# A change to a kernel

A Trainium2 kernel in Tile. Each change is traced through the code before it is run; then its result is given, and at the end why.

## The inputs

From the reference program:

~~~python
D_MODEL = 1024
BATCH = 1
SEQ = 1024
DEPTH = 2
CHUNK = 64
N_EVEN = (DEPTH + 1) // 2
N_ODD = DEPTH // 2
EPS = 1e-6
LRU_WIDTH = D_MODEL // 2
LRU_HEADS = 8
LRU_HEAD_DIM = LRU_WIDTH // LRU_HEADS
LRU_CONV = 4
LRU_C = 8.0
SCONV_WIDTH = D_MODEL // 2
SCONV_K = 3
EVEN_IN = 2 * LRU_WIDTH + 3 * SCONV_WIDTH
SPLIT_EVEN = (LRU_WIDTH, 2 * LRU_WIDTH, 2 * LRU_WIDTH + SCONV_WIDTH, 2 * LRU_WIDTH + 2 * SCONV_WIDTH)
EVEN_MIX = LRU_WIDTH + SCONV_WIDTH
POOL_WIDTH = D_MODEL // 2
POOL_WINDOWS = (2, 4, 8, 16)
POOL_GROUPS = len(POOL_WINDOWS)
POOL_GROUP = POOL_WIDTH // POOL_GROUPS
HGRN_WIDTH = D_MODEL // 2
HGRN_HEADS = 4
HGRN_DK = HGRN_WIDTH // HGRN_HEADS
HGRN_DV = HGRN_WIDTH // HGRN_HEADS
ODD_IN = POOL_WIDTH + 4 * HGRN_WIDTH
SPLIT_ODD = (POOL_WIDTH, POOL_WIDTH + HGRN_WIDTH, POOL_WIDTH + 2 * HGRN_WIDTH, POOL_WIDTH + 3 * HGRN_WIDTH)
ODD_MIX = POOL_WIDTH + HGRN_WIDTH
FFN_DIM = 256 * ((8 * D_MODEL // 3 + 255) // 256)
FFN_K = 3
~~~

The reference program's inputs, by name, type and shape:

~~~text
x: float32 [1, 1024, 1024]
g_mix: float32 [2, 1024]
g_ffn: float32 [2, 1024]
g_final: float32 [1024]
w_in_even: float32 [1, 1024, 2560]
w_out_even: float32 [1, 1024, 1024]
lru_conv_w: float32 [1, 4, 512]
lru_conv_b: float32 [1, 512]
lru_wa: float32 [1, 8, 64, 64]
lru_ba: float32 [1, 512]
lru_wi: float32 [1, 8, 64, 64]
lru_bi: float32 [1, 512]
lru_lambda: float32 [1, 512]
sconv_w: float32 [1, 3, 512]
w_in_odd: float32 [1, 1024, 2560]
w_out_odd: float32 [1, 1024, 1024]
pool_w: float32 [1, 4, 128, 128]
pool_scale: float32 [1, 512]
hgrn_lb_logits: float32 [1, 512]
hgrn_norm_g: float32 [1, 512]
ffn_w_up: float32 [2, 1024, 2816]
ffn_w_gate: float32 [2, 1024, 2816]
ffn_conv_w: float32 [2, 3, 2816]
ffn_conv_b: float32 [2, 2816]
ffn_w_down: float32 [2, 2816, 1024]
~~~

## The kernel

This version passes the check below.

~~~python
from contextlib import ExitStack, nullcontext
import numpy as np
import concourse.bass as bass
import concourse.tile as tile
from concourse import mybir
from concourse.masks import make_identity
from concourse._compat import with_exitstack
F32 = mybir.dt.float32
F32R = mybir.dt.float32r
U8 = mybir.dt.uint8
AF = mybir.ActivationFunctionType
ALU = mybir.AluOpType
P = 128
S = 1024
D = 1024
KT = D // P
FFN = 2816
NF = FFN // P
EPS = 1e-6
WIN = (2, 4, 8, 16)
LEVELS = (1, 2, 4, 8, 16, 32, 64)
CHUNKS = ((11, 11), (9, 9))
KODD = (3, 4, 5, 6, 2, 1, 0, 7)
NEVEN = tuple(t for i in range(4) for t in (i, 4 + i)) + tuple(t for i in range(4) for t in (8 + i, 16 + i, 12 + i))
ORDER = "H0 f2 g0 q1 O0 H1 q3 g1 q2 H2 f3 g2 O1 g3 H3 u2 O2 u3 P2 P3 u1 O3 P1 u0"
YAT = (3, 4, 7, 8)
_PCOLS = [
    ("g_mix", 16), ("g_ffn", 16), ("g_final", 8),
    ("lru_conv_w", 16), ("lru_conv_b", 4), ("lru_ba", 4), ("lru_bi", 4), ("lru_lambda", 4),
    ("sconv_w", 12), ("pool_scale", 4), ("hgrn_lb_logits", 4), ("hgrn_norm_g", 4),
    ("ffn_conv_w", 2 * 3 * NF), ("ffn_conv_b", 2 * NF),
]
PCOL = {}
_o = 0
for _n, _w in _PCOLS:
    PCOL[_n] = _o
    _o += _w
NPC = _o
@with_exitstack
def trunk_kernel(ctx, tc, xT, wie, wout, wio, wv, wug, wdn, wgate, wpool, params, masks, pinv, yT):
    nc = tc.nc
    cpool = ctx.enter_context(tc.tile_pool(name="cpool", bufs=1))
    rawp = ctx.enter_context(tc.tile_pool(name="rawp", bufs=3))
    whp = ctx.enter_context(tc.tile_pool(name="whp", bufs=5))
    qp = ctx.enter_context(tc.tile_pool(name="qp", bufs=41))
    pm = ctx.enter_context(tc.tile_pool(name="pm", bufs=3, space=bass.MemoryType.PSUM))
    pa = ctx.enter_context(tc.tile_pool(name="pa", bufs=2, space=bass.MemoryType.PSUM))
    dp = ctx.enter_context(tc.tile_pool(name="dp", bufs=1, space=bass.MemoryType.DRAM))
    V, A, G, T = nc.vector, nc.scalar, nc.gpsimd, nc.tensor
    prm = cpool.tile([P, NPC], F32, name="prm")
    nc.sync.dma_start(prm, params)
    def pc(name, i):
        c = PCOL[name] + i
        return prm[:, c:c + 1]
    def pcs(name, n):
        c = PCOL[name]
        return prm[:, c:c + n]
    ident = cpool.tile([P, P], F32, name="ident")
    make_identity(nc, ident)
    ones = cpool.tile([P, P], F32, name="ones")
    V.memset(ones, 1.0)
    ones_r = cpool.tile([P, P], F32R, name="ones_r")
    V.tensor_copy(ones_r, ones)
    warm = cpool.tile([P, 8], F32, name="warm")
    A.activation(warm, ones[:, :8], AF.Copy)
    wps = pa.tile([P, 4, P], F32, tag="aux", name="wps")
    for j in range(16):
        T.matmul(wps[:, j % 4, :], ones, ones, start=True, stop=True)
    V.tensor_copy(warm, wps[:, 0, :8])
    mhalf = cpool.tile([P, 8], F32, name="mhalf")
    V.memset(mhalf, -0.5)
    msk = cpool.tile([P, 15, P], U8, name="msk")
    xsp = dp.tile([D, S], F32, name="xsp")
    cnt = [0]
    def uid(s):
        cnt[0] += 1
        return f"{s}_{cnt[0]}"
    def wtile(s):
        return qp.tile([P, S], F32, tag="q", name=uid(s))
    class Halves:
        def __init__(self, s):
            self.t = [qp.tile([P, S], F32R, tag="q", name=uid(s)) for _ in range(2)]
        def __getitem__(self, key):
            p, a, c = key
            return self.t[a][p, c]
    def hltile(s):
        return Halves(s)
    def optile(s):
        return qp.tile([P, 2, 512], F32R, tag="q", name=uid(s))
    def split(dst, src, gcol=None):
        if gcol is None:
            A.activation(dst[:, 0, :], src, AF.Copy)
            V.tensor_tensor(dst[:, 1, :], src, dst[:, 0, :].bitcast(F32), ALU.subtract)
        else:
            A.activation(dst[:, 0, :], src, AF.Identity, scale=gcol)
            V.scalar_tensor_tensor(dst[:, 1, :], src, gcol, dst[:, 0, :].bitcast(F32), ALU.mult, ALU.subtract)
    def split2(dst, sl, src):
        A.activation(dst[:, 0, sl], src, AF.Copy)
        V.tensor_tensor(dst[:, 1, sl], src, dst[:, 0, sl].bitcast(F32), ALU.subtract)
    def rawtile():
        return rawp.tile([P, S], F32, tag="raw", name=uid("raw"))
    def wunit(src, cols):
        raw = rawtile()
        nc.sync.dma_start(raw[:, :cols], src)
        wt = whp.tile([P, 2, 512], F32R, tag="wh", name=uid("wh"))
        split(wt[:, :, :cols], raw[:, :cols])
        return wt
    def block(ws, rhs, parts, evac, prep=None, hooks=None, late=False):
        ps = {}
        nk = sum(parts)
        bounds = []
        k0 = 0
        for pt in parts:
            bounds.append((k0, k0 + pt))
            k0 += pt
        for bi, (k0, k1) in enumerate(bounds):
            if prep is not None:
                for k in range(k0, k1):
                    prep(k)
            for i, w in enumerate(ws):
                if k0 == 0:
                    ps[i] = pm.tile([P, 2, 512], F32, tag="ps", name=uid("ps"))
                if hooks and (bi, i) in hooks:
                    hooks[bi, i]()
                wt = wunit(w[:, k0 * P:k1 * P], (k1 - k0) * P)
                for n in range(2):
                    for k in range(k0, k1):
                        c = slice((k - k0) * P, (k - k0 + 1) * P)
                        for a, b in ((0, 0), (0, 1), (1, 0)):
                            T.matmul(ps[i][:, n, :], wt[:, a, c], rhs[k][:, b, n * 512:(n + 1) * 512],
                                     start=(k == 0 and a == 0 and b == 0), stop=(k == nk - 1 and a == 1))
                if k1 == nk and not late:
                    evac(i, ps[i].rearrange("p a b -> p (a b)"))
        if late:
            for i in range(len(ws)):
                evac(i, ps[i].rearrange("p a b -> p (a b)"))
    def stat_add(ss, i, x):
        if i == 0:
            A.activation(ss[:, :S], x[:, :S], AF.Square)
        else:
            sq = wtile("sq")
            A.activation(sq[:, :S], x[:, :S], AF.Square)
            V.tensor_tensor(ss[:, :S], ss[:, :S], sq[:, :S], ALU.add)
    def norm_cols(ss):
        ms = cpool.tile([P, 8], F32, tag="ms", bufs=2, name=uid("ms"))
        for hf in range(2):
            pt = pa.tile([P, 4, P], F32, tag="aux", name=uid("pst"))
            for j in range(4):
                c = (hf * 4 + j) * P
                T.matmul(pt[:, j, :], ss[:, c:c + P], ones, start=True, stop=True)
            V.tensor_scalar(ms[:, hf * 4:hf * 4 + 4], pt[:, :, 0], 1.0 / D, EPS, ALU.mult, ALU.add)
        rc = cpool.tile([P, 8], F32, tag="rc", bufs=2, name=uid("rc"))
        G.tensor_tensor(rc, ms, mhalf, ALU.pow)
        return rc
    def norm_bcast(rc):
        dg = wtile("dg")
        V.tensor_tensor(dg[:, :S].rearrange("p (a b) -> p a b", b=P), ident[:, None, :].broadcast_to((P, 8, P)),
                        rc[:, :, None].broadcast_to((P, 8, P)), ALU.mult)
        dh = hltile("dh")
        split(dh, dg[:, :S])
        rb = cpool.tile([P, S], F32, tag="rb", name=uid("rb"))
        for hf in range(2):
            sl = slice(hf * 512, hf * 512 + 512)
            pb = pa.tile([P, 512], F32, tag="aux", name=uid("psb"))
            for b in range(2):
                T.matmul(pb, ones_r, dh[:, b, sl], start=(b == 0), stop=(b == 1))
            A.activation(rb[:, sl], pb, AF.Copy)
        return rb
    def load_x(src, i):
        t = wtile("x")
        nc.sync.dma_start(t[:, :S], src[i * P:(i + 1) * P, :])
        return t
    def col4(s):
        return cpool.tile([P, 4], F32, name=s)
    def small_tables():
        lam = pcs("lru_lambda", 4)
        ab, nab, e, den, s1, s2, acc, cc, ncc = (col4(n) for n in
                                               ("ab", "nab", "e1", "den", "s1", "s2", "acc", "cc", "ncc"))
        ec = col4("ec")
        V.memset(ec, float(np.e))
        V.scalar_tensor_tensor(ab, lam, -1.0, lam, ALU.mult, ALU.max)
        V.tensor_scalar(nab, ab, -1.0, 0.0, ALU.mult, ALU.add)
        G.tensor_tensor(e, ec, nab, ALU.pow)
        V.tensor_scalar(den, e, 1.0, 2.0, ALU.mult, ALU.add)
        V.reciprocal(den, den)
        V.tensor_tensor(s1, e, den, ALU.mult)
        V.tensor_tensor(s2, s1, s1, ALU.mult)
        V.memset(acc, 1.0 / 17.0)
        for d in (15, 13, 11, 9, 7, 5, 3, 1):
            V.tensor_tensor(acc, acc, s2, ALU.mult)
            V.tensor_scalar(acc, acc, 1.0, 1.0 / d, ALU.mult, ALU.add)
        V.tensor_tensor(acc, acc, s1, ALU.mult)
        V.tensor_scalar(den, lam, -1.0, 0.0, ALU.mult, ALU.max)
        V.scalar_tensor_tensor(acc, acc, 2.0, den, ALU.mult, ALU.add)
        V.tensor_scalar(cc, acc, 8.0, 0.0, ALU.mult, ALU.add)
        V.tensor_scalar(ncc, acc, -8.0, 0.0, ALU.mult, ALU.add)
        lg = pcs("hgrn_lb_logits", 4)
        d0, pe, pr, lb, ol = (col4(n) for n in ("d0", "pe", "pr", "lb", "ol"))
        V.tensor_tensor(d0, lg, lg, ALU.subtract)
        A.activation(pe, d0, AF.Exp)
        V.reciprocal(pr, pe)
        V.tensor_tensor(pr, pr, pe, ALU.mult)
        V.tensor_tensor(lb, pr, pr, ALU.subtract)
        V.tensor_scalar(ol, lb, -1.0, 1.0, ALU.mult, ALU.add)
        return cc, ncc, lb, ol
    def op(ops, pr, j, src, gcol=None):
        ops[pr, j] = optile("op")
        split(ops[pr, j], src, gcol)
    def build_lo(ops, j, lo, g):
        ta = wtile("ta")
        b12, n1 = ta[:, 0:512], ta[:, 512:S]
        op(ops, 1, j, lo[:, 0:512], g)
        A.activation(b12, lo[:, 512:S], AF.Copy, scale=g)
        V.scalar_tensor_tensor(n1, lo[:, 0:512], g, b12, ALU.mult, ALU.subtract)
        op(ops, 5, j, n1, -1.0)
        return b12, n1
    def build_hi(ops, j, lo_, hi, g2):
        b12, n1 = lo_
        x21, x22 = hi[:, 0:512], hi[:, 512:S]
        tb = wtile("tb")
        t2, t3 = tb[:, 0:512], tb[:, 512:S]
        stt = V.scalar_tensor_tensor
        def s6():
            stt(t2, x22, g2, n1, ALU.mult, ALU.add)
            op(ops, 6, j, t2)
        def s3():
            op(ops, 3, j, x22, g2)
        def s7():
            stt(t3, x22, g2, b12, ALU.mult, ALU.subtract)
            op(ops, 7, j, t3)
        def s2():
            op(ops, 2, j, x21, g2)
        def s4():
            stt(t3, x21, g2, t2, ALU.mult, ALU.subtract)
            op(ops, 4, j, t3)
        return [s6, s3, s7, s2, s4]
    def quad(w1, w2, np_, ops, fin, hooks=None):
        c = np_ * P
        raws = []
        early = tc.high_priority(offset=120) if hooks else nullcontext()
        with early:
            for w in (w1, w2):
                raw = rawtile()
                nc.sync.dma_start(raw[:, :2 * c], w)
                raws += [raw[:, 0:c], raw[:, c:2 * c]]
            a11, a12, a21, a22 = raws
            sa, sb = wtile("sa"), wtile("sb")
            s1, s3, s2, s4 = sa[:, 0:c], sa[:, 512:512 + c], sb[:, 0:c], sb[:, 512:512 + c]
            G.tensor_tensor(s1, a21, a22, ALU.add)
            G.tensor_tensor(s3, a11, a21, ALU.subtract)
            G.tensor_tensor(s2, a22, s3, ALU.subtract)
            G.tensor_tensor(s4, a12, s2, ALU.subtract)
        X = pa.tile([P, 512], F32, tag="aux", name=uid("X"))
        ZY = pm.tile([P, 2, 512], F32, tag="ps", name=uid("ZY"))
        Z, Y = ZY[:, 0, :], ZY[:, 1, :]
        r1, g = wtile("r1"), wtile("g")
        def mm(pr, src, bank, first):
            if hooks and pr in hooks:
                hooks[pr]()
            with tc.high_priority(offset=60) if hooks else nullcontext():
                wt = whp.tile([P, 2, 512], F32R, tag="wh", name=uid("wh"))
                split(wt[:, :, :c], src)
            for j in range(np_):
                for a, b in ((0, 0), (0, 1), (1, 0)):
                    T.matmul(bank, wt[:, a, j * P:j * P + P], ops[pr, j][:, b, :],
                             start=(first and j == 0 and a == 0 and b == 0), stop=(j == np_ - 1 and a == 1),
                             skip_group_check=not first)
        mm(1, a11, X, True)
        A.activation(r1[:, 0:512], X, AF.Copy)
        mm(5, s1, Y, True)
        A.activation(g[:, 0:512], Y, AF.Copy)
        mm(6, s2, X, False)
        A.activation(r1[:, 512:S], X, AF.Copy)
        mm(3, s4, Y, False)
        mm(7, s3, X, False)
        V.tensor_tensor(g[:, 512:S], X, g[:, 0:512], ALU.add)
        mm(2, a12, Z, True)
        V.tensor_tensor(r1, ZY.rearrange("p a b -> p (a b)"), r1, ALU.add)
        mm(4, a22, X, False)
        fin(r1, X, g)
    class Entry:
        def __init__(self, l):
            self.l, self.n, self.x, self.lo, self.ops = l, 0, {}, {}, {}
            self.ss = wtile("ss")
            self.store = [dp.tile([P, S], F32, tag=f"xsd{l}_{n}", name=f"xsd{l}_{n}") for n in range(8)]
        def done(self, n, x):
            nc.sync.dma_start(self.store[n], x)
            self.x[n] = x
            j = n % 4
            g = pc("g_ffn", 8 * self.l + n)
            if n < 4:
                self.lo[n] = build_lo(self.ops, n, x, g)
                self.stat(x)
                return
            steps = build_hi(self.ops, j, self.lo[j], x, g)
            if j == 3:
                self.rest = steps
                return
            for st in steps:
                st()
            self.stat(x)
        def stat(self, x):
            stat_add(self.ss, self.n, x)
            self.n += 1
    def ffn(l, ops, xsd, rb, hooks, last):
        asp = [dp.tile([P, S], F32, tag=f"asp{l}_{f}", name=f"asp{l}_{f}") for f in range(NF)]
        xs = [None] * 8
        def up_gate(f):
            def fin(u, X, g):
                r = rb()
                V.tensor_tensor(u, u, r, ALU.mult)
                V.tensor_tensor(g[:, 0:512], X, r[:, 0:512], ALU.mult)
                V.tensor_tensor(g[:, 512:S], g[:, 512:S], r[:, 512:S], ALU.mult)
                c = wtile("c")
                base = (l * 3) * NF + f
                A.activation(c, u, AF.Identity, scale=pc("ffn_conv_w", base + 2 * NF))
                for d in (2, 1):
                    V.scalar_tensor_tensor(c[:, d:S], u[:, 0:S - d], pc("ffn_conv_w", base + (2 - d) * NF), c[:, d:S],
                                           ALU.mult, ALU.add)
                A.activation(c, c, AF.Gelu_apprx_tanh, bias=pc("ffn_conv_b", l * NF + f))
                V.tensor_tensor(c, c, g, ALU.mult)
                nc.sync.dma_start(asp[f], c)
            quad(wug[l, 0, f], wug[l, 1, f], 4, ops, fin, hooks if f == 0 else None)
        for f in range(NF):
            up_gate(f)
        def load(src, s):
            t = wtile(s)
            nc.sync.dma_start(t, src)
            return t
        def halves(f):
            y = hltile("a")
            split(y, load(asp[f], "al"))
            return y
        f0 = 0
        for nk in CHUNKS[l]:
            ys = [halves(f) for f in range(f0, f0 + nk)]
            cols = slice(f0 * P, (f0 + nk) * P)
            parts = [4] * (nk // 4) + ([nk % 4] if nk % 4 else [])
            for ns in ((0, 4, 1), (5,), (2,), (6,), (3,), (7,)):
                if f0 == 0:
                    for n in ns:
                        xs[n] = load(xsd[n], "x")
                def dacc(i, ps):
                    x = xs[ns[i]]
                    V.tensor_tensor(x, x, ps, ALU.add)
                block([wdn[l, n][:, cols] for n in ns], ys, parts, dacc)
            f0 += nk
        if last:
            wfin = [wdn[l, n][:, f0 * P:NF * P] for n in range(8)]
            final_down(xs, [halves(f) for f in range(f0, NF)], wfin, [down_weights(wfin, 0)])
        return xs
    def down_weights(ws, n2):
        t = hltile("wd")
        for j in range(2):
            w = ws[2 * n2 + j]
            raw = rawtile()
            nc.sync.dma_start(raw[:, :w.shape[1]], w)
            split2(t, slice(j * 512, j * 512 + w.shape[1]), raw[:, :w.shape[1]])
        return t
    def final_down(xs, ys, ws, wts):
        nk = len(ys)
        wts += [down_weights(ws, n2) for n2 in (1, 2, 3)]
        chunks = ((0, 512), (512, 256), (768, 256))
        st = {}
        def mms(ps, n, ks, sl):
            for k in ks:
                o = (n % 2) * 512 + k * P
                for a, b in ((0, 0), (0, 1), (1, 0)):
                    T.matmul(ps, wts[n // 2][:, a, o:o + P], ys[k][:, b, sl],
                             start=(k == 0 and a == 0 and b == 0), stop=(k == nk - 1 and a == 1))
        def acc(c, n, ps):
            c0, w = chunks[c]
            x = xs[n][:, c0:c0 + w]
            V.tensor_tensor(x, x, ps, ALU.add)
            if n == 0:
                st[c] = wtile("ss")
                A.activation(st[c][:, :w], x, AF.Square)
                return
            sq = wtile("sq")
            A.activation(sq[:, :w], x, AF.Square)
            if n == 7:
                st[c, "sq"] = sq
            else:
                V.tensor_tensor(st[c][:, :w], st[c][:, :w], sq[:, :w], ALU.add)
        def rstd1(c):
            nt = chunks[c][1] // P
            pt = pa.tile([P, 4, P], F32, tag="aux", name=uid("pst"))
            for j in range(nt):
                js = slice(j * P, j * P + P)
                T.matmul(pt[:, j, :], st[c][:, js], ones, start=True, stop=False)
                T.matmul(pt[:, j, :], st[c, "sq"][:, js], ones, start=False, stop=True)
            ms = cpool.tile([P, 8], F32, tag="ms", bufs=2, name=uid("ms"))
            V.tensor_scalar(ms[:, :nt], pt[:, :nt, 0], 1.0 / D, EPS, ALU.mult, ALU.add)
            rc = cpool.tile([P, 8], F32, tag="rc", bufs=2, name=uid("rc"))
            G.tensor_tensor(rc[:, :nt], ms[:, :nt], mhalf[:, :nt], ALU.pow)
            st[c, "rc"] = rc
        def rstd2(c):
            w = chunks[c][1]
            rc = st[c, "rc"]
            pb = pa.tile([P, 4, P], F32, tag="aux", name=uid("psb"))
            for j in range(w // P):
                T.matmul(pb[:, j, :], rc[:, j:j + 1].broadcast_to((P, P)), ident, start=True, stop=True)
            pb = pb.rearrange("p a b -> p (a b)")[:, :w]
            st[c, "rb"] = wtile("rb")
            A.activation(st[c, "rb"][:, :w], pb, AF.Copy)
            st[c, "ps"] = pb if c == 2 else st[c, "rb"][:, :w]
        def out(c, n0, nn):
            c0, w = chunks[c]
            y = wtile("y")
            for n in range(n0, n0 + nn):
                x = xs[n][:, c0:c0 + w]
                o = y[:, (n - n0) * w:(n - n0 + 1) * w]
                if (n // 2) % 2 == 0 or c == 2 and n < 6:
                    V.scalar_tensor_tensor(o, x, pc("g_final", n), st[c, "ps"], ALU.mult, ALU.mult)
                else:
                    A.activation(x, x, AF.Copy, scale=pc("g_final", n))
                    G.tensor_tensor(o, x, st[c, "rb"][:, :w], ALU.mult)
            nc.sync.dma_start(yT[n0 * P:(n0 + nn) * P, c0:c0 + w].rearrange("(n p) t -> p n t", p=P),
                              y[:, :nn * w].rearrange("p (n t) -> p n t", t=w))
        sl = slice(0, 512)
        pss = {}
        for n in range(6):
            if n % 2 == 0:
                pss[n // 2] = pm.tile([P, 2, 512], F32, tag="ps", name=uid("ps"))
            mms(pss[n // 2][:, n % 2, :], n, range(nk - 1), sl)
        for n in range(6):
            mms(pss[n // 2][:, n % 2, :], n, (nk - 1,), sl)
            acc(0, n, pss[n // 2][:, n % 2, :])
        for n in (6, 7):
            ps = pm.tile([P, 2, 512], F32, tag="ps", name=uid("ps"))
            mms(ps[:, 0, :], n, range(nk), sl)
            acc(0, n, ps[:, 0, :])
        for c in (1, 2):
            c0, w = chunks[c]
            for n in range(8):
                ps = pm.tile([P, 2, 512], F32, tag="ps", name=uid("ps"))
                if n == 2:
                    rstd1(c - 1)
                if n == 4:
                    rstd2(c - 1)
                mms(ps[:, 0, :w], n, range(nk), slice(c0, c0 + w))
                acc(c, n, ps[:, 0, :w])
                if c == 1 and n >= 4:
                    out(0, n - 4, 1)
                elif c == 2:
                    out(0, 4 + n, 1) if n < 4 else out(1, 2 * n - 8, 2)
        rstd1(2)
        rstd2(2)
        for n in (0, 2, 6, 4):
            out(2, n, 2)
    def out_proj(l, ys, load, entry, hooks=None):
        xs = {}
        def ev(n, ps):
            V.tensor_tensor(xs[n], xs[n], ps, ALU.add)
            entry.done(n, xs[n])
        for ns in ((0, 4, 1), (5,), (2,), (6,), (3,), (7,)):
            for n in ns:
                xs[n] = load(n)
            block([wout[l, n] for n in ns], ys, (4, 4), lambda i, ps: ev(ns[i], ps),
                  hooks=hooks if ns[0] == 0 else None)
    xs, hs = [], []
    rs, tabs = {}, {}
    def he1():
        wraw = wtile("wraw")
        nc.sync.dma_start(wraw[:, :S], wgate)
        tabs["wa"] = hltile("wa")
        split(tabs["wa"], wraw[:, :S])
        tabs["t"] = small_tables()
    def he2():
        rs["r2"] = wtile("r2")
        A.activation(rs["r2"][:, :S], rs["rb"], AF.Square)
    ys = [None] * 8
    st = {}
    def ev_xa(i, ps):
        if i == 0:
            he2()
        rb = rs["rb"]
        xa = wtile("xa")
        V.tensor_tensor(xa, ps, rb, ALU.mult)
        st["xa", i] = xa
    def xa_conv(i):
        xa = st.pop(("xa", i))
        xc = wtile("xc")
        A.activation(xc, xa, AF.Identity, scale=pc("lru_conv_w", 12 + i), bias=pc("lru_conv_b", i))
        for j in range(3):
            d = 3 - j
            V.scalar_tensor_tensor(xc[:, d:S], xa[:, 0:S - d], pc("lru_conv_w", 4 * j + i), xc[:, d:S],
                                   ALU.mult, ALU.add)
        xh = hltile("xch")
        split(xh, xc[:, :S])
        st["xc", i] = xc, xh
    def lru(i):
        xc, xh = st.pop(("xc", i))
        gates = []
        for g, bn in ((0, "lru_ba"), (1, "lru_bi")):
            gt = wtile("gate")
            for n in range(2):
                pg = pa.tile([P, 512], F32, tag="aux", name=uid("pg"))
                o = (g * 4 + i) * P
                for a, b in ((0, 0), (0, 1), (1, 0)):
                    T.matmul(pg, tabs["wa"][:, a, o:o + P], xh[:, b, n * 512:n * 512 + 512],
                             start=(a == 0 and b == 0), stop=(a == 1))
                A.activation(gt[:, n * 512:n * 512 + 512], pg, AF.Sigmoid, bias=pc(bn, i))
            gates.append(gt)
        r, ig = gates
        th = wtile("th")
        A.activation(th[:, :S], r[:, :S], AF.Tanh, scale=tabs["t"][0][:, i:i + 1])
        A.activation(r[:, :S], r[:, :S], AF.Exp, scale=tabs["t"][1][:, i:i + 1])
        V.tensor_tensor(ig[:, :S], ig[:, :S], xc[:, :S], ALU.mult)
        A.activation(xc[:, :S], r[:, :S], AF.Square)
        V.scalar_tensor_tensor(th[:, :S], xc[:, :S], 1.0, th[:, :S], ALU.add, ALU.mult)
        A.activation(th[:, :S], th[:, :S], AF.Sqrt)
        V.memset(th[:, 0:1], 1.0)
        V.tensor_tensor(ig[:, :S], ig[:, :S], th[:, :S], ALU.mult)
        V.tensor_tensor_scan(th[:, :S], r[:, :S], ig[:, :S], 0.0, ALU.mult, ALU.add)
        st["h"] = th
    def ev_ga(i, ps):
        ga = wtile("ga")
        V.tensor_tensor(ga[:, :S], ps, rs["rb"], ALU.mult)
        st["ga", i] = ga
    def ya_out(i):
        ga = st.pop(("ga", i))
        lru(i)
        A.activation(ga[:, :S], ga[:, :S], AF.Gelu_apprx_tanh)
        th = st["h"]
        V.tensor_tensor(th[:, :S], th[:, :S], ga[:, :S], ALU.mult)
        y = hltile("ya")
        split(y, th[:, :S])
        ys[i] = y
    def ev_hb(i, ps):
        t = wtile("hb")
        V.tensor_tensor(t[:, :S], ps, rs["r2"][:, :S], ALU.mult)
        st["hb"] = t
    def ev_cg(i, ps):
        t = st["hb"]
        p = wtile("p")
        V.tensor_tensor(p, ps, t, ALU.mult)
        A.activation(t, p, AF.Identity, scale=pc("sconv_w", 8 + i))
        for j in range(2):
            d = 2 - j
            V.scalar_tensor_tensor(t[:, d:S], p[:, 0:S - d], pc("sconv_w", 4 * j + i), t[:, d:S], ALU.mult, ALU.add)
        V.tensor_tensor(t[:, :S], t[:, :S], rs["rb"], ALU.mult)
    def ev_bg(i, ps):
        t = st["hb"]
        V.tensor_tensor(t[:, :S], ps, t[:, :S], ALU.mult)
        y = hltile("yb")
        split(y, t[:, :S])
        ys[4 + i] = y
    seq = []
    for i in range(4):
        seq += [(ev_xa, i), (ev_ga, i)]
    for i in range(4):
        seq += [(ev_hb, i), (ev_cg, i), (ev_bg, i)]
    seq = [(fn, i, t) for t, (fn, i) in enumerate(seq)]
    head = seq[:3]
    ss0 = wtile("ss")
    ps3 = [pm.tile([P, 2, 512], F32, tag="ps", name=uid("ps")) for _ in head]
    wts = []
    def prep(k):
        x = wtile("x")
        h = hltile("h")
        nh = 2 if k == 0 else 1
        raw = rawtile()
        wt = whp.tile([P, 2, 512], F32R, tag="wh", name=uid("wh"))
        for q in range(nh):
            sl = slice(q * S // nh, (q + 1) * S // nh)
            nc.sync.dma_start(x[:, sl], xT[k * P:(k + 1) * P, sl])
            if q == 0:
                nc.sync.dma_start(raw[:, :384].rearrange("p (t c) -> p t c", c=P),
                                  wie[0:3, :, k * P:(k + 1) * P].rearrange("t p c -> p t c"))
                A.activation(wt[:, 0, :384], raw[:, :384], AF.Copy)
            A.activation(h[:, 0, sl], x[:, sl], AF.Identity, scale=pc("g_mix", k))
            if q == 0:
                V.tensor_tensor(wt[:, 1, :384], raw[:, :384], wt[:, 0, :384].bitcast(F32), ALU.subtract)
            V.scalar_tensor_tensor(h[:, 1, sl], x[:, sl], pc("g_mix", k), h[:, 0, sl].bitcast(F32),
                                   ALU.mult, ALU.subtract)
        xs.append(x)
        hs.append(h)
        wts.append(wt)
    def head_mm(k, i):
        for n in range(2):
            for a, b in ((0, 0), (0, 1), (1, 0)):
                T.matmul(ps3[i][:, n, :], wts[k][:, a, i * P:i * P + P], hs[k][:, b, n * 512:n * 512 + 512],
                         start=(k == 0 and a == 0 and b == 0), stop=(k == KT - 1 and a == 1))
    prep(0)
    prep(1)
    for k in range(KT):
        if k + 2 < KT:
            prep(k + 2)
        for m in {5: (5, 6), 6: (7,), 7: ()}.get(k, (k,)):
            stat_add(ss0, m, xs[m])
        for i in range(3):
            if k == KT - 2 and i == 0:
                rs["rc"] = norm_cols(ss0)
            if k == KT - 1 and i == 2:
                rs["rb"] = norm_bcast(rs["rc"])
                he1()
            head_mm(k, i)
    for i in range(3):
        head[i][0](head[i][1], ps3[i].rearrange("p a b -> p (a b)"))
    xa_conv(0)
    xa_conv(1)
    cc, ncc, lb, ol = tabs["t"]
    for fn, i, t in seq[3:]:
        block([wie[t]], hs, (4, 4), lambda _, ps: fn(i, ps))
        if fn is ev_xa:
            xa_conv(i)
        if t in YAT:
            ya_out(YAT.index(t))
    def ffn_layer(l, entry, last=False):
        box = {}
        def h1():
            box["rc"] = norm_cols(entry.ss)
        def h2():
            box["rb"] = norm_bcast(box["rc"])
        s6, s3, s7, s2, s4 = entry.rest
        def last_stat():
            s7()
            entry.stat(entry.x[7])
        def cols():
            s2()
            h1()
        hooks = {5: s6, 6: s3, 3: last_stat, 7: cols, 2: s4, 4: h2}
        return ffn(l, entry.ops, entry.store, lambda: box["rb"], hooks, last)
    entry = Entry(0)
    out_proj(0, ys, lambda n: load_x(xT, n), entry)
    xs = ffn_layer(0, entry)
    def pairs(t):
        return t[:, :S].rearrange("p (c o t) -> p c o t", o=2, t=P)
    def parts(t):
        v = t.rearrange("p (c o t) -> p c o t", o=2, t=P)
        return v[:, :, 0, :], v[:, :, 1, ::-1]
    hs = []
    ss = wtile("ss")
    for i in range(KT):
        h = hltile("h")
        g = pc("g_mix", KT + i)
        for o in range(2):
            xv = parts(xs[i][:, :S])[o]
            hi, lo = (pairs(h[:, a, :])[:, :, o, :] for a in range(2))
            A.activation(hi, xv, AF.Identity, scale=g)
            V.scalar_tensor_tensor(lo, xv, g, hi.bitcast(F32), ALU.mult, ALU.subtract)
        hs.append(h)
    for i in range(KT):
        sq = ss if i == 0 else wtile("sq")
        for o in range(2):
            A.activation(pairs(sq)[:, :, o, :], parts(xs[i][:, :S])[o], AF.Square)
        if i > 0:
            V.tensor_tensor(ss[:, :S], ss[:, :S], sq[:, :S], ALU.add)
    for i in range(8):
        nc.sync.dma_start(xsp[i * P:(i + 1) * P, :], xs[i][:, :S])
    wp_sb = cpool.tile([P, 4, P], F32, tag="gw", name="wp_sb")
    nc.sync.dma_start(wp_sb, wpool)
    pinv_sb = cpool.tile([P, 4, 16], F32, name="pinv_sb")
    nc.sync.dma_start(pinv_sb, pinv)
    for j0, j1 in ((0, 8), (8, 15)):
        mf = wtile("mf")
        nc.sync.dma_start(mf[:, :(j1 - j0) * P], masks[:, j0 * P:j1 * P])
        V.tensor_copy(msk[:, j0:j1, :], mf[:, :(j1 - j0) * P].rearrange("p (a b) -> p a b", b=P))
    od = {}
    def ho1():
        od["rc"] = norm_cols(ss)
    def ho2():
        od["rb"] = norm_bcast(od["rc"])
    vt = []
    def vslice(c, hd):
        o = (c % 2) * 512 + hd * P
        return vt[c // 2][:, o:o + P]
    ys = [None] * 8
    hst = {}
    def ev_q(i, ps):
        q = wtile("q")
        rp = od["rb"].rearrange("p (c o t) -> p c o t", o=2, t=P)
        pp = ps.rearrange("p (c o t) -> p c o t", o=2, t=P)
        for o in range(2):
            V.tensor_tensor(pairs(q)[:, :, 1 - o, :], pp[:, :, o, :], rp[:, :, o, :], ALU.mult)
        hst[i, "q"] = q
    def ev_f(i, ps):
        z = wtile("fz")
        V.tensor_tensor(z[:, :S], ps, od["rb"], ALU.mult)
        f = wtile("f")
        A.activation(f[:, :S], z[:, :S], AF.Sigmoid)
        A.activation(z[:, :S], z[:, :S], AF.Sigmoid, scale=-1.0)
        V.tensor_scalar(f[:, :S], f[:, :S], ol[:, i:i + 1], lb[:, i:i + 1], ALU.mult, ALU.add)
        V.tensor_scalar(z[:, :S], z[:, :S], ol[:, i:i + 1], 0.0, ALU.mult, ALU.add)
        hst[i, "f"] = f
        hst[i, "k"] = z
    def ev_g(i, ps):
        g = wtile("g")
        V.tensor_tensor(g[:, :S], ps, od["rb"], ALU.mult)
        sg = wtile("sg")
        A.activation(sg[:, :S], g[:, :S], AF.Sigmoid)
        V.scalar_tensor_tensor(g[:, :S], g[:, :S], pc("hgrn_norm_g", i), sg[:, :S], ALU.mult, ALU.mult)
        hst[i, "g"] = g
    def hgrn(hd):
        q, f, kl = (hst.pop((hd, n)) for n in "qfk")
        qr = wtile("qr")
        qp, fp, rp, kp = pairs(q), pairs(f), pairs(qr), pairs(kl)
        for o in range(2):
            V.tensor_tensor(rp[:, :, 1 - o, :], qp[:, :, 1 - o, :], fp[:, :, o, :], ALU.mult)
        at = wtile("at")
        ap = pairs(at)
        G.memset(at[:, :S], 0.0)
        def tile_of(t, c, odd_first=False):
            c = c ^ 1 if odd_first else c
            return t[:, c * P:c * P + P]
        for hf in range(2):
            pl = pa.tile([P, 4, P], F32, tag="aux", name=uid("pl"))
            for j in range(4):
                c = hf * 4 + j
                T.matmul(pl[:, j, :], tile_of(kl, c), tile_of(q, c, True), start=True, stop=True)
            dst = at[:, hf * 512:hf * 512 + 512].rearrange("p (a b) -> p a b", b=P)
            V.copy_predicated(dst, msk[:, 14, None, :].broadcast_to((P, 4, P)), pl)
        ft = wtile("ft")
        mt = wtile("mt")
        fcur = f[:, :S]
        off = 0
        def halves(x, h):
            return x.rearrange("p c (b z i) -> p c b z i", z=2, i=h)
        for li, h in enumerate(LEVELS):
            nt = P // h
            m = mt[:, (li % 2) * 512:(li % 2) * 512 + 512].rearrange("p (c t) -> p c t", t=P)
            m5 = halves(m, h)
            k5 = [halves(kp[:, :, o, :], h) for o in range(2)]
            r5 = [halves(rp[:, :, 1 - o, :], h) for o in range(2)]
            f5 = fcur.rearrange("p (c o b z) -> p c o b z", c=4, o=2, z=2)
            for o in range(2):
                V.tensor_copy(m5[:, :, :, o, :], k5[o][:, :, :, o, :])
            pl = pa.tile([P, 4, P], F32, tag="aux", name=uid("pl"))
            for c in range(4):
                r = qr[:, c * 2 * P:(c + 1) * 2 * P]
                r = bass.AP(tensor=r.tensor, offset=r.offset,
                            ap=[list(r.ap[0]), [2 * h, nt // 2], [h + P, 2], [1, h]])
                T.matmul(pl[:, c, :], m[:, c, :], r, start=True, stop=True)
            for o in range(2):
                V.copy_predicated(ap[:, :, o, :], msk[:, 2 * li + o, None, :].broadcast_to((P, 4, P)), pl)
                fb = [f5[:, :, o, :, z, None].broadcast_to((P, 4, nt // 2, h)) for z in range(2)]
                x = r5[o][:, :, :, 1 - o, :]
                V.tensor_tensor(x, x, fb[o], ALU.mult)
                x = k5[o][:, :, :, o, :]
                V.tensor_tensor(x, x, fb[1 - o], ALU.mult)
            nb = S // (2 * h)
            f2 = fcur.rearrange("p (b two) -> p b two", two=2)
            fn = ft[:, off:off + nb]
            V.tensor_tensor(fn, f2[:, :, 0], f2[:, :, 1], ALU.mult)
            fcur = fn
            off += nb
        ktr = wtile("ktr")
        for hf in range(2):
            pl = pa.tile([P, 4, P], F32, tag="aux", name=uid("pk"))
            for j in range(4):
                c = slice((hf * 4 + j) * P, (hf * 4 + j + 1) * P)
                T.transpose(pl[:, j, :], kl[:, c], ident)
            A.activation(ktr[:, hf * 512:hf * 512 + 512], pl.rearrange("p a b -> p (a b)"), AF.Copy)
        sst = wtile("sst")
        for hf in range(2):
            pl = pa.tile([P, 4, P], F32, tag="aux", name=uid("pu"))
            js = range(4) if hf == 0 else range(3)
            for j in js:
                c = hf * 4 + j
                T.matmul(pl[:, j, :], ktr[:, c * P:c * P + P], vslice(c, hd), start=True, stop=True)
            for j in js:
                c = hf * 4 + j
                dst = sst[:, (c + 1) * P:(c + 2) * P] if c < 7 else None
                if c == 0:
                    A.activation(dst, pl[:, j, :], AF.Copy)
                else:
                    V.scalar_tensor_tensor(dst, sst[:, c * P:c * P + P], fcur[:, c:c + 1], pl[:, j, :],
                                           ALU.mult, ALU.add)
        o = wtile("o")
        sq = wtile("sqo")
        for hf in range(2):
            po = pa.tile([P, 4, P], F32, tag="aux", name=uid("po"))
            for j in range(4):
                c = hf * 4 + j
                T.matmul(po[:, j, :], at[:, c * P:c * P + P], vslice(c, hd), start=True, stop=(c == 0))
                if c > 0:
                    T.matmul(po[:, j, :], tile_of(qr, c, True), sst[:, c * P:c * P + P], start=False, stop=True)
            A.activation(o[:, hf * 512:hf * 512 + 512], po.rearrange("p a b -> p (a b)"), AF.Copy)
        A.activation(sq[:, :S], o[:, :S], AF.Square)
        ms = cpool.tile([P, 8], F32, tag="ms", bufs=2, name=uid("ms"))
        V.tensor_reduce(ms, sq[:, :S].rearrange("p (a b) -> p a b", b=P), mybir.AxisListType.X, ALU.add)
        V.tensor_scalar(ms, ms, 1.0 / P, EPS, ALU.mult, ALU.add)
        rr = cpool.tile([P, 8], F32, tag="rr", bufs=2, name=uid("rr"))
        G.tensor_tensor(rr, ms, mhalf, ALU.pow)
        o3 = o[:, :S].rearrange("p (a b) -> p a b", b=P)
        V.tensor_tensor(o3, o3, rr[:, :, None].broadcast_to((P, 8, P)), ALU.mult)
        hst[hd, "o"] = o
    def hgrn_out(hd):
        o, g = hst.pop((hd, "o")), hst.pop((hd, "g"))
        ydt = wtile("ydt")
        for hf in range(2):
            po = pa.tile([P, 4, P], F32, tag="aux", name=uid("pt"))
            for j in range(4):
                c = hf * 4 + j
                T.transpose(po[:, j, :], o[:, c * P:c * P + P], ident)
            gp = g[:, hf * 512:hf * 512 + 512].rearrange("p (c o t) -> p c o t", o=2, t=P)
            po = po.rearrange("p (c o) t -> p c o t", o=2)
            dp_ = parts(ydt[:, hf * 512:hf * 512 + 512])
            for o2 in range(2):
                V.tensor_tensor(dp_[o2], po[:, :, o2, :], gp[:, :, o2, :], ALU.mult)
        y = hltile("yd")
        split(y, ydt[:, :S])
        ys[KODD.index(4 + hd)] = y
    def ev_u(i, ps):
        win = WIN[i]
        u = wtile("pu")
        rp = od["rb"].rearrange("p (c o t) -> p c o t", o=2, t=P)
        pp = ps.rearrange("p (c o t) -> p c o t", o=2, t=P)
        for o in range(2):
            V.tensor_tensor(parts(u[:, :S])[o], pp[:, :, o, :], rp[:, :, o, :], ALU.mult)
        cur = u
        d = 1
        while d < win:
            nx = wtile("pl")
            V.tensor_copy(nx[:, :d], cur[:, :d])
            V.tensor_tensor(nx[:, d:S], cur[:, d:S], cur[:, 0:S - d], ALU.add)
            cur = nx
            d *= 2
        V.tensor_tensor(cur[:, :16], cur[:, :16], pinv_sb[:, i, :], ALU.mult)
        V.scalar_tensor_tensor(cur[:, 16:S], cur[:, 16:S], 1.0 / win, u[:, 16:S], ALU.mult, ALU.subtract)
        V.tensor_tensor(cur[:, :16], cur[:, :16], u[:, :16], ALU.subtract)
        hst["pool", i] = cur
    def pool_mm(i):
        cur = hst.pop(("pool", i))
        y = hltile("yc")
        for n in range(2):
            sl = slice(n * 512, n * 512 + 512)
            pg = pa.tile([P, 512], F32, tag="aux", name=uid("pp"))
            T.matmul(pg, wp_sb[:, i, :], cur[:, sl], start=True, stop=True)
            A.activation(y[:, 0, sl], pg, AF.Copy, scale=pc("pool_scale", i))
            V.scalar_tensor_tensor(y[:, 1, sl], pg, pc("pool_scale", i), y[:, 0, sl].bitcast(F32),
                                   ALU.mult, ALU.subtract)
        ys[KODD.index(i)] = y
    def run(fn, i, t):
        block([wio[t]], hs, (4, 4), lambda _, ps: fn(i, ps))
    head = ((ev_f, 0, 8), (ev_q, 0, 4), (ev_f, 1, 9))
    block([wio[t] for _, _, t in head], hs, (4, 4), lambda i, ps: head[i][0](head[i][1], ps),
          hooks={(0, 2): ho1, (1, 1): ho2}, late=True)
    wvh = []
    for k2 in range(4):
        t = hltile("wv")
        for j in range(2):
            raw = rawtile()
            nc.sync.dma_start(raw[:, :512], wv[:, 2 * k2 + j, :])
            split2(t, slice(j * 512, j * 512 + 512), raw[:, :512])
        wvh.append(t)
    vt += [wtile("v") for _ in range(4)]
    pv = {}
    for tts in ((0, 1, 2), (3,)):
        for k0, k1 in ((0, 4), (4, 8)):
            for t2 in tts:
                if k0 == 0:
                    pv[t2] = pm.tile([P, 2, 512], F32, tag="ps", name=uid("ps"))
                for q in range(2):
                    tsl = slice((2 * t2 + q) * P, (2 * t2 + q + 1) * P)
                    for k in range(k0, k1):
                        for a, b in ((0, 0), (0, 1), (1, 0)):
                            T.matmul(pv[t2][:, q, :], hs[k][:, a, tsl],
                                     wvh[k // 2][:, b, (k % 2) * 512:(k % 2) * 512 + 512],
                                     start=(k == 0 and a == 0 and b == 0), stop=(k == 7 and a == 1))
                if k1 == 8:
                    for q in range(2):
                        A.activation(vt[t2][:, q * 512:q * 512 + 512], pv[t2][:, q, :], AF.Copy,
                                     scale=od["rc"][:, 2 * t2 + q:2 * t2 + q + 1])
    step = {"q": lambda i: run(ev_q, i, 4 + i), "f": lambda i: run(ev_f, i, 8 + i), "g": lambda i: run(ev_g, i, 12 + i),
            "u": lambda i: run(ev_u, i, i), "H": hgrn, "O": hgrn_out, "P": pool_mm}
    for w in ORDER.split():
        step[w[0]](int(w[1]))
    entry = Entry(1)
    out_proj(1, ys, lambda n: load_x(xsp, n), entry, {(0, 2): lambda: pool_mm(0)})
    ffn_layer(1, entry, True)
def _layout(inp):
    a = {k: np.asarray(v) for k, v in inp.items()}
    f = np.float32
    def tiles(w):
        k, n = w.shape
        return np.ascontiguousarray(w.reshape(k // P, P, n // P, P).transpose(2, 1, 0, 3)).reshape(n // P, P, k)
    out = {}
    out["xT"] = np.ascontiguousarray(a["x"][0].T)
    out["wie"] = tiles(a["w_in_even"][0])[list(NEVEN)]
    out["wout"] = np.stack([tiles(a["w_out_even"][0]),
                            tiles(a["w_out_odd"][0].reshape(KT, P, D)[list(KODD)].reshape(D, D))])
    wo = a["w_in_odd"][0]
    out["wio"] = tiles(np.concatenate([wo[:, :1536], wo[:, 2048:]], axis=1))
    out["wv"] = np.ascontiguousarray(wo[:, 1536:2048].reshape(KT, P, 512).transpose(1, 0, 2))
    out["wug"] = np.stack([np.stack([tiles(a["ffn_w_up"][l]), tiles(a["ffn_w_gate"][l])]) for l in range(2)])
    out["wdn"] = np.stack([tiles(a["ffn_w_down"][l]) for l in range(2)])
    g = np.zeros((P, 2, 4, P), f)
    for gi, nm in enumerate(("lru_wa", "lru_wi")):
        w = a[nm][0]
        for h in range(8):
            o = (h % 2) * 64
            g[o:o + 64, gi, h // 2, o:o + 64] = w[h]
    out["wgate"] = g.reshape(P, 8 * P)
    out["wpool"] = np.ascontiguousarray(a["pool_w"][0].transpose(1, 0, 2))
    cols = [a[n].reshape(-1, P).T for n, _ in _PCOLS]
    out["params"] = np.ascontiguousarray(np.concatenate(cols, axis=1))
    s = np.arange(P)[:, None]
    t = np.arange(P)[None, :]
    m = np.zeros((P, 15, P), f)
    for li, h in enumerate(LEVELS):
        m[:, 2 * li] = (s // (2 * h) == t // (2 * h)) & ((s // h) % 2 == 0) & ((t // h) % 2 == 1)
        m[:, 2 * li + 1] = m[:, 2 * li].T
    m[:, 14] = s == t
    out["masks"] = m.reshape(P, 15 * P)
    pi = np.zeros((P, 4, 16), f)
    for i, w in enumerate(WIN):
        pi[:, i] = (f(1.0) / np.minimum(np.arange(1, 17), w).astype(f))[None]
    out["pinv"] = pi
    return out
_INS = ["xT", "wie", "wout", "wio", "wv", "wug", "wdn", "wgate", "wpool", "params", "masks", "pinv"]
def kernel(**inputs):
    import concourse.bacc as _bacc
    from concourse.bass_utils import run_bass_kernel_spmd as _run
    lay = _layout(inputs)
    nc = _bacc.Bacc("TRN2", target_bir_lowering=False, num_devices=1)
    arrays, args = {}, []
    for name in _INS:
        a = lay[name]
        arrays[f"in_{name}_dram"] = a
        args.append(nc.dram_tensor(f"in_{name}_dram", a.shape, mybir.dt.from_np(a.dtype), kind="ExternalInput").ap())
    args.append(nc.dram_tensor("out_0_dram", (D, S), F32, kind="ExternalOutput").ap())
    with tile.TileContext(nc) as tc:
        trunk_kernel(tc, *args)
    r = _run(nc, [arrays], core_ids=[0])
    return np.ascontiguousarray(r.results[0]["out_0_dram"].T)[None]
~~~

## The check

Each version is built for the chip and then run in the instruction-level simulator with its race detector on. The run must end, and the outputs must be finite and agree with the reference within bounds. A version can fail by a data race, a semaphore race, a deadlock, NaN or inf, wrong values, a read of memory that it has not written, or a refusal by the build. The simulator fills memory that was never written with NaN and refuses most reads of bytes that still belong to an earlier tile. Tile gives a tile its slot at its first write; tiles of one tag take their slots in the order in which the code first writes them, while other ready work may be reordered; a deadlock over slots is found when the kernel is built.

## Change 1, to the kernel above

~~~diff
--- before.py
+++ after.py
@@ -40,9 +40,10 @@
 def trunk_kernel(ctx, tc, xT, wie, wout, wio, wv, wug, wdn, wgate, wpool, params, masks, pinv, yT):
     nc = tc.nc
     cpool = ctx.enter_context(tc.tile_pool(name="cpool", bufs=1))
-    rawp = ctx.enter_context(tc.tile_pool(name="rawp", bufs=3))
+    rawp = ctx.enter_context(tc.tile_pool(name="rawp", bufs=6))
     whp = ctx.enter_context(tc.tile_pool(name="whp", bufs=5))
-    qp = ctx.enter_context(tc.tile_pool(name="qp", bufs=41))
+    hp = ctx.enter_context(tc.tile_pool(name="hp", bufs=26))
+    wp = ctx.enter_context(tc.tile_pool(name="wp", bufs=15))
     pm = ctx.enter_context(tc.tile_pool(name="pm", bufs=3, space=bass.MemoryType.PSUM))
     pa = ctx.enter_context(tc.tile_pool(name="pa", bufs=2, space=bass.MemoryType.PSUM))
     dp = ctx.enter_context(tc.tile_pool(name="dp", bufs=1, space=bass.MemoryType.DRAM))
@@ -76,17 +77,20 @@
         cnt[0] += 1
         return f"{s}_{cnt[0]}"
     def wtile(s):
-        return qp.tile([P, S], F32, tag="q", name=uid(s))
+        return wp.tile([P, S], F32, tag="w", name=uid(s))
     class Halves:
         def __init__(self, s):
-            self.t = [qp.tile([P, S], F32R, tag="q", name=uid(s)) for _ in range(2)]
+            self.t = [hp.tile([P, S], F32R, tag="h", name=uid(s)) for _ in range(2)]
         def __getitem__(self, key):
             p, a, c = key
             return self.t[a][p, c]
     def hltile(s):
         return Halves(s)
-    def optile(s):
-        return qp.tile([P, 2, 512], F32R, tag="q", name=uid(s))
+    class Pair(Halves):
+        def __init__(self, *t):
+            self.t = t
+    def optile(s, pool, tag):
+        return pool.tile([P, 2, 512], F32R, tag=tag, name=uid(s))
     def split(dst, src, gcol=None):
         if gcol is None:
             A.activation(dst[:, 0, :], src, AF.Copy)
@@ -98,7 +102,7 @@
         A.activation(dst[:, 0, sl], src, AF.Copy)
         V.tensor_tensor(dst[:, 1, sl], src, dst[:, 0, sl].bitcast(F32), ALU.subtract)
     def rawtile():
-        return rawp.tile([P, S], F32, tag="raw", name=uid("raw"))
+        return rawp.tile([P, 512], F32, tag="raw", name=uid("raw"))
     def wunit(src, cols):
         raw = rawtile()
         nc.sync.dma_start(raw[:, :cols], src)
@@ -204,7 +208,7 @@
         V.tensor_scalar(ol, lb, -1.0, 1.0, ALU.mult, ALU.add)
         return cc, ncc, lb, ol
     def op(ops, pr, j, src, gcol=None):
-        ops[pr, j] = optile("op")
+        ops[pr, j] = optile("op", *((wp, "w") if pr in (2, 4) and j == 3 else (hp, "h")))
         split(ops[pr, j], src, gcol)
     def build_lo(ops, j, lo, g):
         ta = wtile("ta")
@@ -234,15 +238,15 @@
             stt(t3, x21, g2, t2, ALU.mult, ALU.subtract)
             op(ops, 4, j, t3)
         return [s6, s3, s7, s2, s4]
-    def quad(w1, w2, np_, ops, fin, hooks=None):
+    def quad(w1, w2, np_, ops, fin, hooks=None, freed=None):
         c = np_ * P
         raws = []
         early = tc.high_priority(offset=120) if hooks else nullcontext()
         with early:
             for w in (w1, w2):
-                raw = rawtile()
-                nc.sync.dma_start(raw[:, :2 * c], w)
-                raws += [raw[:, 0:c], raw[:, c:2 * c]]
+                for q in range(2):
+                    raws.append(rawtile()[:, 0:c])
+                    nc.sync.dma_start(raws[-1], w[:, q * c:(q + 1) * c])
             a11, a12, a21, a22 = raws
             sa, sb = wtile("sa"), wtile("sb")
             s1, s3, s2, s4 = sa[:, 0:c], sa[:, 512:512 + c], sb[:, 0:c], sb[:, 512:512 + c]
@@ -265,6 +269,8 @@
                     T.matmul(bank, wt[:, a, j * P:j * P + P], ops[pr, j][:, b, :],
                              start=(first and j == 0 and a == 0 and b == 0), stop=(j == np_ - 1 and a == 1),
                              skip_group_check=not first)
+            if freed and pr != 4:
+                freed()
         mm(1, a11, X, True)
         A.activation(r1[:, 0:512], X, AF.Copy)
         mm(5, s1, Y, True)
@@ -320,20 +326,26 @@
                 A.activation(c, c, AF.Gelu_apprx_tanh, bias=pc("ffn_conv_b", l * NF + f))
                 V.tensor_tensor(c, c, g, ALU.mult)
                 nc.sync.dma_start(asp[f], c)
-            quad(wug[l, 0, f], wug[l, 1, f], 4, ops, fin, hooks if f == 0 else None)
-        for f in range(NF):
-            up_gate(f)
+            quad(wug[l, 0, f], wug[l, 1, f], 4, ops, fin, hooks if f == 0 else None,
+                 (lambda: first.append(halves(len(first)))) if f == NF - 1 else None)
         def load(src, s):
             t = wtile(s)
             nc.sync.dma_start(t, src)
             return t
         def halves(f):
-            y = hltile("a")
-            split(y, load(asp[f], "al"))
-            return y
+            al = hp.tile([P, S], F32, tag="h", name=uid("al"))
+            nc.gpsimd.dma_start(al, asp[f])
+            hi = hp.tile([P, S], F32R, tag="h", name=uid("a"))
+            A.activation(hi, al, AF.Copy)
+            V.tensor_tensor(al.bitcast(F32R), al, hi.bitcast(F32), ALU.subtract)
+            return Pair(hi, al.bitcast(F32R))
+        first = []
+        for f in range(NF):
+            up_gate(f)
         f0 = 0
         for nk in CHUNKS[l]:
-            ys = [halves(f) for f in range(f0, f0 + nk)]
+            ys = first + [halves(f) for f in range(f0 + len(first), f0 + nk)]
+            first = []
             cols = slice(f0 * P, (f0 + nk) * P)
             parts = [4] * (nk // 4) + ([nk % 4] if nk % 4 else [])
             for ns in ((0, 4, 1), (5,), (2,), (6,), (3,), (7,)):
~~~

### Trace

1. The hunks in order.
 - Pools: `rawp` goes from 3 to 6 bufs. `qp` (41) becomes `hp` (26, tag "h") plus `wp` (15, tag "w").
 - `wtile` takes "w" and `Halves` takes "h". A new `Pair` wraps existing tiles, and `optile` takes a pool and a tag.
 - `rawtile` shrinks from [P, 1024] to [P, 512].
 - `op` sends (2,3) and (4,3) to "w" and every other operand to "h".
 - `quad` makes four raw loads instead of two and calls `freed` after each product except 4.
 - `ffn`: in the last f, `halves(0..5)` are requested early. `halves` loads on the gpsimd queue into an "h" tile and writes the low half in place.
 - The first chunk starts from `first`.

2. Space. Raw tiles took 3 × 4096 = 12288 bytes per partition and now take 6 × 2048 = 12288. The other tiles were 41 × 4096, and 26 + 15 = 41 of the same size remain. The total is unchanged.

3. Does every raw user fit 512 columns? `block` parts are at most 4, so 512. `prep` uses 384. `wv` uses 512. `down_weights` in layer 1 has 22 − 18 = 4 k-tiles, so 512. In `quad`, c = 512 and `w[:, q * c:(q + 1) * c]` gives columns 0:512 and 512:1024 of each weight, so a11, a12, a21, a22 keep their meaning. All fit.

4. `Pair(Halves)` sets `self.t` to a tuple of two, and `__getitem__` indexes it by the half. For an `al` tile, the high half is a rounded copy. Then `V.tensor_tensor(al.bitcast(F32R), al, hi.bitcast(F32), ALU.subtract)` writes the same addresses elementwise. `tensor_tensor` has no 2-port mode by the Trainium skill's VectorE page, so input and output run along one order and exact overlap does no harm. The activation reads `al` before that write, a dependency Tile tracks. The value equals the old one.

5. Names: `first = []` is bound before the loop that calls `up_gate`, and the lambda appends to it only at f = 21. `freed` fires after pr = 1, 5, 6, 3, 7, 2, so it makes halves(0) to halves(5). These read `asp[0..5]`, stored at f = 0..5. The chunk then adds halves(6) to halves(nk−1), so the indices match for 11 and for 9. The move of the load to the gpsimd queue leaves its wait on the store to Tile.

6. Now the slots of "h" in the even mixer. `hs` holds 16, `wa` 2, and each `xch` 2. At ya 3 the sum is 16 + 2 + 6 + 2 = 26, and the last y waits for `xch` and `wa`, whose readers are finished gate matmuls. After t = 8 there are 24 held, and yb 0 makes 26. Does yb 1 at t = 13 block? It wants 2 more while `hs` is needed up to t = 19. Its split waits, as do those of yb 2 and yb 3, but the matmuls and the PSUM reads of the blocks t = 14..19 take only PSUM, raw, "wh" and "w" tiles. The "w" tiles hb 1, 2, 3, r2 and p stay under 15. The matmuls of t = 19 then free 16 "h" slots, so this is a delay only.

7. `out_proj(0)`: ys hold 16, leaving 10 for operands. Order 0, 4, 1 takes 2 + 5 + 2 = 9, and n = 5 gets one before stalling at (3,1). Can the remaining blocks still run, so that ys are freed? In "w" the held tiles would be ss, x5, tb5, x2, ta2, x6, tb6, x3, ta3, x7, perhaps ta1, with one sq at a time: about 12 of 15. The evacuations need only `xs[n]` and PSUM, so the matmuls of n = 7 complete and release 16 slots. This also passes.

8. Next, the first `quad` of `ffn(0)`. The operand count is the product list 1, 5, 6, 3, 7, 2, 4, each with j = 0..3: 7 × 4 = 28. By `(wp, "w") if pr in (2, 4) and j == 3`, two go to "w". So 26 are in "h", exactly its bufs. How long do they live? `ops[pr, j]` is read by `mm` in every f from 0 to 21, so none is released before the matmuls of f = 21.

9. Does anything else ask for "h" during f = 0? The hooks are `{5: s6, 6: s3, 3: last_stat, 7: cols, 2: s4, 4: h2}`.
 - s6, s3 and s7 create (6,3), (3,3), (7,3) in "h", bringing it to 26.
 - s2 and s4 create (2,3), (4,3) in "w".
 - h2 calls `norm_bcast`, which the diff does not touch and which does `dh = hltile("dh")` followed by `split(dh, dg[:, :S])`. `Halves` now draws from `hp`, so this is two more tiles of tag "h": 28 wanted against 26.

10. Could those two slots come free by other work running ahead?
 - `dh` feeds `T.matmul(pb, ones_r, dh[:, b, sl], ...)`, which gives `rb`. `fin` of f = 0 needs it in `V.tensor_tensor(u, u, r, ALU.mult)` and `V.tensor_tensor(g[:, 0:512], X, r[:, 0:512], ALU.mult)`.
 - To free an operand, the matmuls of f = 21 must have run. Each quad begins with `X` of tag "aux", bufs 2. The f = 1 `X` is first written after the two `psb` tiles of the same tag in code order, and `psb` needs `dh`.
 - Even apart from that order, X of f = 0 stays held until `fin` reads it, and with r1 and g it waits for `rb`.
 So `dh` waits for f = 21, f = 21 waits for f = 1, and f = 1 waits for `psb`, which waits for `dh`. The cycle is closed on every schedule.

11. Were earlier "h" tiles still a possible donor? ys of `out_proj` and `hs` are dead by then, and the 26 operands occupy what they released. The old pool had 41 slots in common: 28 operands and 2 `dh` left 11 for work tiles, so the same request was met there. The split is what removes it.

12. Remaining places. The odd mixer's start needs 16 + 2 for `dh`, then 8 for `wvh`, at most 26. The chunk halves take 22 or 18 plus one at a time. Layer 1's `ffn` repeats the count of step 9.

13. Weighing: values, space and indices of the rewritten `halves` and `quad` held. The one certain fault is the slot count of "h" at `dh` in layer 0's first quad, a circular wait which the scheduler should meet while building, before any simulated value exists. The forecast is a deadlock over slots.

Verdict before the run: it deadlocks (chance of passing: 4 in 100).

### Result

The version deadlocked.

~~~text
DeadlockException: Deadlock detected!
Tile raw_363_2701 (needed by I-2702, InstDMACopy from kernel.py::249) is waiting for a slot of tag 'raw' of pool 'rawp' (bufs=6); all of that tag's slots are held by raw_343_2559, raw_344_2561, raw_345_2563, raw_346_2565, raw_361_2697, raw_362_2699.
Tile dh_336_2521 (needed by I-2523, InstActivation from kernel.py::96) is waiting for a slot of tag 'h' of pool 'hp' (bufs=26); all of that tag's slots are held by op_239_1859, op_240_1864, op_244_1901, op_245_1904, op_246_1908, op_247_1911, op_248_1915, op_253_1953, op_254_1958, op_263_2029, op_264_2032, op_265_2036, op_266_2039, op_267_2043, op_276_2113, op_277_2118, op_286_2189, op_287_2192, op_288_2196, op_289_2199, op_290_2203, op_299_2273, op_300_2278, op_320_2405, op_322_2424, op_324_2444.
If the tiles on a line above must be live at the same time, raise bufs= for their tag or give some of them another tag.
  line 936, in kernel: with tile.TileContext(nc) as tc:
~~~

## Trying a fix

Steps 9 and 10 found this. `dh_336_2521` waits on "h", whose 26 holders are all `op` tiles. The "raw" line follows: four holders are f = 1 pieces, two f = 2, and `raw_363_2701` is the third piece of f = 2. One repair is to give both `dh` halves slots outside "h".

~~~diff
--- before.py
+++ after.py
@@ -161,5 +161,5 @@
         V.tensor_tensor(dg[:, :S].rearrange("p (a b) -> p a b", b=P), ident[:, None, :].broadcast_to((P, 8, P)),
                         rc[:, :, None].broadcast_to((P, 8, P)), ALU.mult)
-        dh = hltile("dh")
+        dh = Pair(*[wp.tile([P, S], F32R, tag="w", name=uid("dh")) for _ in range(2)])
         split(dh, dg[:, :S])
         rb = cpool.tile([P, S], F32, tag="rb", name=uid("rb"))
~~~

The 26 operands now fit "h" alone. In the first quad, "w" holds at most about 12 of 15 when `dg` and both `dh` halves join, and these leave once `rb` is made. Elsewhere, the odd mixer peaks near 14 in "w" without `dh`; its late `yd` and `yc` halves wait in "h" until u0 frees `hs`, a delay only. Space is unchanged. The main risk is a miscount in the later parts, which the first deadlock hid. Chance of passing: 86 in 100.

The patched version passed the check.

The run confirms that both `dh` halves find slots in "w" and that no later place deadlocks; it does not confirm the estimates of 12 and 14 tiles, and the patched version was not run on a chip. The patch cures the fault. It gives up two "w" slots for work tiles while each `dh` lives. Sending two more operands to "w" in `op` is another place, untested, and would hold them through f = 21.

## Why change 1 failed

The deciding rule is that a tile waits for a slot of its own tag, and such a wait cannot end when every holder is released only by work that needs the waiting tile. The message confirms the full tag; the code supplies the cycle. Before the change, `norm_bcast` was protected by the 41 shared slots, of which operands and `dh` together took 30.

On a chip. The build stops while the instructions are being ordered, so no program exists and nothing reaches a chip.

The trace in hindsight. The forecast was right, by the true cause. Steps 8 to 10 decided it, and the message bears out their count.

One slip: step 12's "22 or 18 plus one at a time" adds a tile that does not exist. `halves` makes only `hi` and `al`, both inside the `Pair`, so 11 give 22 and 9 give 18 in all.

Step 7's "about 12 of 15" was an estimate. The failing run already shows that the build gets past the stalls weighed in steps 6 and 7. Step 12's places were not reached there; the patched version passed them with the same 26 and 15 slots, though with `dh` in "w". Layer 1 repeats the fault, and the same patched line covers it there.

To carry over. When a shared tile pool is split by tag, add up for each new tag the tiles that live through a long loop, then every request made inside it, including those from helpers the diff leaves untouched and calls through hooks. If the long-lived tiles and the requested ones together exceed `bufs`, check whether a requested tile is needed before any of the holders can be released.
